# A change to a kernel

A Trainium2 kernel in raw Bass. Each change is traced through the code before it is run; then its result is given, and at the end why.

## The inputs

From the reference program:

~~~python
D_MODEL = 1024
BATCH = 1
SEQ = 512
DEPTH = 2
HEAD_DIM = 64
MLA_HEADS = 8
MLA_NOPE = 64
MLA_ROPE = 32
MLA_V = 64
MLA_Q_LORA = 384
MLA_KV_LORA = 256
ROPE_THETA = 10000.0
SWA_HEADS = 8
SWA_KV_HEADS = 2
SWA_WINDOW = 128
REL_BUCKETS = 32
REL_MAX_DIST = 128
FOX_HEADS = 16
D_FF = 4 * D_MODEL
D_PLE = 256
BLOCK_Q = 128
DN_ALPHA = (2 * DEPTH) ** 0.25
DN_BETA = (8 * DEPTH) ** -0.25
NORM_EPS = 1e-5
NEG_INF = -1e30
N_EVEN = (DEPTH + 1) // 2
N_ODD = DEPTH // 2
EVEN_SPLIT = (MLA_Q_LORA, MLA_KV_LORA, MLA_ROPE, SWA_HEADS * HEAD_DIM,
              SWA_KV_HEADS * HEAD_DIM, SWA_KV_HEADS * HEAD_DIM)
EVEN_IN = MLA_Q_LORA + MLA_KV_LORA + MLA_ROPE + (SWA_HEADS + 2 * SWA_KV_HEADS) * HEAD_DIM
EVEN_MIX = MLA_HEADS * MLA_V + SWA_HEADS * HEAD_DIM
ODD_SPLIT = (FOX_HEADS * HEAD_DIM, FOX_HEADS * HEAD_DIM, FOX_HEADS * HEAD_DIM, FOX_HEADS)
ODD_IN = 3 * FOX_HEADS * HEAD_DIM + FOX_HEADS
ODD_MIX = FOX_HEADS * HEAD_DIM
DEPTH_2 = 1
GLA_HEADS = 4
GLA_DK = 64
def setup_inputs(seed=0):
    out = dict(first_inputs(seed))
    for name, value in second_inputs(seed + 1).items():
        if name != "x":
            out[name + "_2"] = value
    return out
def setup_inputs(seed=0):
    import zlib
    import numpy as np
    out = dict(_drawn_inputs(seed))
    spreads = {}
    factors = {'ev_q_norm': 8.0,
     'ev_kv_norm': 8.0,
     'ev_sinks': 32.602,
     'ple_b_gate': 7.487,
     'b_gate_2': 8.0,
     'gla_norm_g_2': 7.882,
     'norm2_g_2': 4.797,
     'norm_f_g_2': 22.575,
     'rel_bias': 3.003}
    for name, (base, spread) in spreads.items():
        noise = np.random.default_rng([zlib.crc32(name.encode()), seed]).standard_normal(out[name].shape)
        drawn = base * np.exp(spread * noise) if base else spread * noise
        out[name] = __import__('jax').numpy.asarray(drawn.astype(out[name].dtype))
    for name, factor in factors.items():
        out[name] = (out[name] * factor).astype(out[name].dtype)
    return out
~~~

## The kernel

This version passes the check below. Parts that the changes do not touch are left out, as marked.

~~~python
from contextlib import ExitStack
import numpy as np
import concourse.bass as bass
from concourse import mybir
F32 = mybir.dt.float32
F32R = mybir.dt.float32r
ALU = mybir.AluOpType
ACT = mybir.ActivationFunctionType
P = 128
S = 512
T = S // P
D = 1024
KD = D // P
UNIT = 512
CHUNK = 2 * UNIT
RAW = 4
WS = 2
DEPTH = 2
ALPHA = (2 * DEPTH) ** 0.25
LN_EPS, RMS_EPS = 1e-5, 1e-6
BIG = 1e30
HD = 64
MLA_H, SWA_H, FOX_H = 8, 8, 16
ROPE = 32
MLA_SCALE = (HD + ROPE) ** -0.5
Q_LORA, KV_LORA = 384, 256
BUCKETS, MAX_DIST, WINDOW = 32, 128, 128
D_FF, D_FF2 = 4096, 2816
HT_TILES = D_FF // P
PLE_K = 2
GLA_H, DK, DV, GCH = 4, 64, 128, 64
NCH = S // GCH
RANK = 16
GATE_NORM = 16.0
STAGES = [("qs", 4), ("cq", 4), ("ckv", 4), ("uq", 3), ("kn", 1), ("vm", 1), ("out0", 8),
# ... lines 36 to 38 left out
FIRST, CHUNKS = {}, 0
# ... lines 40 to 42 left out
CAUSAL_AT = [0, 128, 384, 768]
WINDOW_AT = [0, 128, 384, 640]
CAUSAL_S = [(0, 0), (2, 0), (0, 128), (1, 0)]
WINDOW_S = [(0, 0), (0, 128), (1, 0), (1, 256)]
CAUSAL_ORDER = [(3, 1), (0, 3), (2, 3), (1, 4)]
WINDOW_ORDER = [(0, 2), (1, 2), (2, 4), (3, 4)]
CAUSAL_T = [0, 512, 1024, 896]
WINDOW_T = [0, 256, 512, 768]
CONST_ALL = 16 * 10
E_FIRST = 7
E_FOX = 13
FOX0 = 16
def kind_of(h):
    return "mla" if h < MLA_H else "swa" if h < FOX0 else "fox"
def block_order(kind):
    return WINDOW_ORDER if kind == "swa" else CAUSAL_ORDER
def item_slot(h):
    return h % 2 if h < MLA_H else h // 2 % 2
def staged_count(h):
    return 2 * (h + 1) if h < MLA_H else 2 * (MLA_H + (h - MLA_H) // 2 + 1)
def swa_head(h):
    j = (h - MLA_H) // 2
    return j + 4 * (h % 2)
def out_tile(h):
    return h // 2 if h < FOX0 else (h - FOX0) // 2
class Order:
    def __init__(self, engine, sem):
        self.engine, self.sem, self.n, self.extra = engine, sem, 0, 0
    def __call__(self, instruction):
        self.n += 1
        instruction.then_inc(self.sem, 1)
        self.engine.wait_ge(self.sem, self.n + self.extra)
    def stand(self):
        self.n += 1
        self.engine.sem_inc(self.sem, 1)
def over_chunks(engine, a, b, body):
    n = (b - a) // RAW
    if n > 1:
        with engine.Fori(0, n) as i:
            for j in range(a, a + RAW):
                body(i, j)
    elif n:
        for j in range(a, a + RAW):
            body(0, j)
    for j in range(a + n * RAW, b):
        body(0, j)
def program(nc, d, out, stop=None):
    ctx = ExitStack()
    with ctx:
        def sb(name, shape, dt=F32, at=ctx):
            return at.enter_context(nc.sbuf_tensor(name, shape, dt))
        def sem(name):
            return ctx.enter_context(nc.semaphore(name))
        X = sb("X", [P, T, D])
        XTH = sb("XTH", [P, KD, S], F32R)
        XTL = sb("XTL", [P, KD, S], F32R)
        RW = sb("RW", [P, RAW, CHUNK])
        WH = sb("WH", [P, WS, CHUNK], F32R)
        WL = sb("WL", [P, WS, CHUNK], F32R)
        IDENT = sb("IDENT", [P, P])
        MASKROW = sb("MASKROW", [P, S])
        CHUNKTRI = sb("CHUNKTRI", [P, P])
        IDENT_R = sb("IDENT_R", [P, P], F32R)
        TRI_R = sb("TRI_R", [P, P], F32R)
        CHUNKTRI_R = sb("CHUNKTRI_R", [P, P], F32R)
        EPS = sb("EPS", [P, 2])
        ONE = sb("ONE", [P, 1])
        MV = sb("MV", [P, T, 2])
        BNS = sb("BNS", [P, T, 12])
        STD = sb("STD", [P, T])
        RSTD = sb("RSTD", [P, T])
        NMR = sb("NMR", [P, T])
        MN = sb("MN", [P, 2, T])
        SM = sb("SM", [P, 2, T])
        ES = sb("ES", [P, T])
        NB = sb("NB", [P, 2, T])
        PS = ctx.enter_context(nc.psum_tensor("PS", [P, 8, S], F32))
        PSF = PS[:, :, :].rearrange("p b n -> p (b n)")
        TRI = MASKROW[:, S - P:S]
        prepare = ExitStack()
        XS = sb("XS", [P, KD, S], at=prepare)
        CQ = sb("CQ", [P, T, Q_LORA + KV_LORA], at=prepare)
        CTH = sb("CTH", [P, 5, S], F32R, at=prepare)
        CTL = sb("CTL", [P, 5, S], F32R, at=prepare)
        ROT = sb("ROT", [P, 4, S], at=prepare)
        ONEHOT = sb("ONEHOT", [BUCKETS + 1, 3 * P], at=prepare)
        REL = sb("REL", [BUCKETS + 1, SWA_H], at=prepare)
        prepare.close()
        attend = ExitStack()
        AQH = sb("AQH", [P, 2, S], F32R, at=attend)
        AQL = sb("AQL", [P, 2, S], F32R, at=attend)
        AKH = sb("AKH", [P, 2, S], F32R, at=attend)
        AKL = sb("AKL", [P, 2, S], F32R, at=attend)
        AVH = sb("AVH", [P, 2, T, P], F32R, at=attend)
        AVL = sb("AVL", [P, 2, T, P], F32R, at=attend)
        PB = sb("PB", [P, 2, 1280], at=attend)
        PTH = sb("PTH", [P, 2, 1280], F32R, at=attend)
        PTL = sb("PTL", [P, 2, 1280], F32R, at=attend)
        BC = sb("BC", [P, 2, S], at=attend)
        first = ExitStack()
        QM = sb("QM", [P, MLA_H, S], at=first)
        KM = sb("KM", [P, MLA_H, S], at=first)
        VM = sb("VM", [P, T, 512], at=first)
        QS = sb("QS", [P, T, S], at=first)
        KS = sb("KS", [P, S], at=first)
        VS = sb("VS", [P, T, P], at=first)
        BIAS = sb("BIAS", [P, SWA_H, 2 * P], at=first)
        ROPET = sb("ROPET", [P, S], at=first)
        GAIN = sb("GAIN", [P, 5], at=first)
        SINK = sb("SINK", [P, SWA_H], at=first)
        NSINK = sb("NSINK", [P, SWA_H], at=first)
        CMV = sb("CMV", [P, 8, 2], at=first)
        CBN = sb("CBN", [P, 8, 6], at=first)
        CSTD = sb("CSTD", [P, 8], at=first)
        CRS = sb("CRS", [P, 8], at=first)
        first.close()
        second = ExitStack()
        QF = sb("QF", [P, KD, S], at=second)
        KF = sb("KF", [P, KD, S], at=second)
        VF = sb("VF", [P, T, D], at=second)
        STEPS = sb("STEPS", [P, 7 * P], at=second)
        SWR = sb("SWR", [P, KD, RANK], at=second)
        SWH = sb("SWH", [P, KD, RANK], F32R, at=second)
        SWL = sb("SWL", [P, KD, RANK], F32R, at=second)
        BF = sb("BF", [P, RANK], at=second)
        LZ = sb("LZ", [P, T * RANK], at=second)
        LA = sb("LA", [P, T * RANK], at=second)
        LF = sb("LF", [P, T * RANK], at=second)
        CC_ROWS = sb("CC_ROWS", [RANK, S], at=second)
        CTOK = sb("CTOK", [P, T, RANK], at=second)
        second.close()
        attend.close()
        dense = ExitStack()
        G = sb("G", [P, 2, D], at=dense)
        BG = sb("BG", [P, D], at=dense)
        Y = sb("Y", [P, 2, D], at=dense)
        HT = sb("HT", [P, HT_TILES, S], at=dense)
        HSH = sb("HSH", [P, 2, S], F32R, at=dense)
        HSL = sb("HSL", [P, 2, S], F32R, at=dense)
        GT = sb("GT", [P, 2, S], at=dense)
# ... lines 183 to 185 left out
        SG = sb("SG", [P, T, S], at=embed)
        ER = sb("ER", [P, PLE_K, S], at=embed)
        EH = sb("EH", [P, PLE_K, S], F32R, at=embed)
        EL = sb("EL", [P, PLE_K, S], F32R, at=embed)
        embed.close()
        third = ExitStack()
        QG = sb("QG", [P, 2, S], at=third)
        KG = sb("KG", [P, 2, S], at=third)
        VH = sb("VH", [P, T, 512], F32R, at=third)
        VL = sb("VL", [P, T, 512], F32R, at=third)
        GG = sb("GG", [P, T, 512], at=third)
        CB = sb("CB", [P, T, S], at=third)
        CW = sb("CW", [P, T, 3], at=third)
        U = sb("U", [P, T, S + 2], at=third)
        CV = sb("CV", [P, T, S], at=third)
        TWR = sb("TWR", [P, KD, RANK], at=third)
        TWH = sb("TWH", [P, KD, RANK], F32R, at=third)
        TWL = sb("TWL", [P, KD, RANK], F32R, at=third)
        PA = sb("PA", [P, T, RANK], at=third)
        PAT = sb("PAT", [32, S], at=third)
        WG = sb("WG", [RANK + 1, 2 * P], at=third)
        GL = sb("GL", [P, T, 2 * P], at=third)
        GA = sb("GA", [P, T, 2 * P], at=third)
        GLH = sb("GLH", [P, T, 2 * P], F32R, at=third)
        GLL = sb("GLL", [P, T, 2 * P], F32R, at=third)
        BT = sb("BT", [P, 2, S], at=third)
        QI = sb("QI", [P, 2, S], at=third)
        KI = sb("KI", [P, 2, S], at=third)
        KK = sb("KK", [P, 2, S], at=third)
        QIH = sb("QIH", [P, 2, P], F32R, at=third)
        QIL = sb("QIL", [P, 2, P], F32R, at=third)
        QEH = sb("QEH", [P, 2, 2, P], F32R, at=third)
        QEL = sb("QEL", [P, 2, 2, P], F32R, at=third)
        KIH = sb("KIH", [P, 2, P], F32R, at=third)
        KIL = sb("KIL", [P, 2, P], F32R, at=third)
        SMF = sb("SMF", [P, 512], at=third)
        SMH = sb("SMH", [P, 512], F32R, at=third)
        SML = sb("SML", [P, 512], F32R, at=third)
        KTH = sb("KTH", [P, 2 * P], F32R, at=third)
        KTL = sb("KTL", [P, 2 * P], F32R, at=third)
        DEC = sb("DEC", [P, 2, NCH], at=third)
        ST = sb("ST", [P, 2, 2 * DV], at=third)
        STH = sb("STH", [P, 2, 2, 2 * DV], F32R, at=third)
        STL = sb("STL", [P, 2, 2, 2 * DV], F32R, at=third)
        GN = sb("GN", [P, DV], at=third)
        OBN = sb("OBN", [P, 16, 6], at=third)
        OMV = sb("OMV", [P, 16, 2], at=third)
        OSTD = sb("OSTD", [P, 16], at=third)
        ORS = sb("ORS", [P, 16], at=third)
        third.close()
        landed = [sem(f"raw_landed{j}") for j in range(RAW)]
        hi_split = sem("hi_split")
        lo_split = sem("lo_split")
        chunk_used = sem("chunk_used")
# ... lines 240 to 242 left out
        bias_out = sem("bias_out")
        bias_stored = sem("bias_stored")
# ... lines 245 to 260 left out
        sunk = sem("sinks_exp")
        expd = sem("exponentials")
        normed = sem("normalised")
        turned = sem("probs_turned")
# ... lines 265 to 269 left out
        bc_landed = [sem(f"bc_landed{j}") for j in range(2)]
# ... lines 271 to 306 left out
        BOUND = [(True, "layer", 0), (True, "layer", 1), (False, None, None), (True, "layer", 2),
                 (True, "layer", 3), (False, "rms", 4), (True, "rms", 5), (True, "rms", 6)]
        NORMS = [b for b in range(8) if BOUND[b][1]]
        def fox_heads(engine, body):
            for h in (FOX0, FOX0 + 1):
                body(h, 0)
            with engine.Fori(0, 3) as r:
                for h in range(FOX0 + 2, FOX0 + 6):
                    body(h, r)
            for h in (FOX0 + 14, FOX0 + 15):
                body(h, 0)
        @block.sync
        def _(sp):
            def load(i, j):
                if j >= RAW:
                    sp.wait_ge(lo_split, j - RAW + 1 + RAW * i)
                sp.dma_start(RW[:, j % RAW, :], d["stream"][RAW * i + j]).then_inc(landed[j % RAW], 16)
# ... lines 324 to 330 left out
            if boundaries > 3:
                def load_row(h, r):
                    if h == FOX0:
                        sp.wait_ge(rows_stored, 16)
                    if h >= FOX0 + 2:
                        sp.wait_ge(masked, 4 * (h - 1) + 16 * r)
                    src = d["gate_rows"][bass.ds(h - FOX0 + 4 * r, 1), :].to_broadcast([P, S])
                    sp.dma_start(BC[:, h % 2, :], src).then_inc(bc_landed[h % 2], 16)
                fox_heads(sp, load_row)
                over_chunks(sp, cut, last, load)
# ... lines 341 to 355 left out
            def cut(i, j):
                pool.wait_ge(landed[j % RAW], 16 * (j // RAW + 1) + 16 * i)
                if j >= WS:
                    pool.wait_ge(chunk_used, j - WS + 1 + RAW * i)
                pool.sem_inc(hi_split, 1)
                pool.tensor_scalar(WH[:, j % WS, :], RW[:, j % RAW, :], 1.0, 1.0,
                                   ALU.mult, ALU.mult).then_inc(hi_split, 1)
                pool.wait_ge(hi_split, 2 * (j + 1) + 2 * RAW * i)
                pool.tensor_tensor(WL[:, j % WS, :], RW[:, j % RAW, :], WH[:, j % WS, :].bitcast(F32),
                                   ALU.subtract).then_inc(lo_split, 1)
            def stage(hi, lo, src, done):
                own(pool.tensor_scalar(hi, src, 1.0, 1.0, ALU.mult, ALU.mult))
                pool.tensor_tensor(lo, src, hi.bitcast(F32), ALU.subtract).then_inc(done, 1)
            def stage_looped(hi, lo, src, done):
                own.stand()
                own(pool.tensor_tensor(hi, src, ONE[:, 0:1].to_broadcast([P, S]), ALU.mult))
                own.stand()
                pool.tensor_tensor(lo, src, hi.bitcast(F32), ALU.subtract).then_inc(done, 1)
            def stage_mla(h):
                s = h % 2
                stage(AQH[0:96, s, :], AQL[0:96, s, :], QM[0:96, h, :], staged)
                stage(AKH[0:96, s, :], AKL[0:96, s, :], KM[0:96, h, :], staged)
            def stage_pair(s, q, k):
                stage(AQH[:, s, :], AQL[:, s, :], q, staged)
                stage(AKH[:, s, :], AKL[:, s, :], k, staged)
            def stage_values(s, v):
                stage(AVH[:, s, :, :], AVL[:, s, :, :], v, vstaged)
# ... lines 383 to 443 left out
        def _(pe):
            def mm(o, a, b, start, stop):
                return pe.matmul(o, a, b, start=start, stop=stop)
            def mm3(o, ah, al, bh, bl, start, stop):
                mm(o, ah, bh, start, False)
                mm(o, ah, bl, False, False)
                return mm(o, al, bh, False, stop)
            def chunk(c, r=0, ready=True):
                if ready:
                    pe.wait_ge(lo_split, c + 1 + r)
            def features(c, bank, r=0, columns=(0, 128, 256, 384), k_tiles=KD):
                for k in range(k_tiles):
                    cc, u = c + k // 2, UNIT * (k % 2)
                    if k % 2 == 0:
                        chunk(cc, r)
                    for m, col in enumerate(columns):
                        w = slice(u + col, u + col + P)
                        x = mm3(PS[:, bank + m, :], WH[:, cc % WS, w], WL[:, cc % WS, w],
                                XTH[:, k, :], XTL[:, k, :], k == 0, k == k_tiles - 1)
                    if k % 2:
                        x.then_inc(chunk_used, 1)
            def tokens(c, bank, h=XTH, l=XTL, k_tiles=KD):
                for k in range(k_tiles):
                    cc, u = c + k // 2, UNIT * (k % 2)
                    if k % 2 == 0:
                        chunk(cc)
                    for t in range(T):
                        ts = slice(t * P, (t + 1) * P)
                        w = slice(u, u + UNIT)
                        x = mm3(PS[:, bank + t, :], h[:, k, ts], l[:, k, ts],
                                WH[:, cc % WS, w], WL[:, cc % WS, w], k == 0, k == k_tiles - 1)
                    if k % 2:
                        x.then_inc(chunk_used, 1)
            def wide(c, r, h, l, first, last):
                chunk(c, r)
                for t in range(T):
                    ts = slice(t * P, (t + 1) * P)
                    for n in range(2):
                        w = slice(UNIT * n, UNIT * (n + 1))
                        x = mm3(PS[:, 2 * t + n, :], h[:, ts], l[:, ts],
                                WH[:, c % WS, w], WL[:, c % WS, w], first, last)
                    if last and t < T - 1:
                        x.then_inc(tile_done, 1)
                x.then_inc(chunk_used, 1)
            def outward(c):
                for k in range(KD):
                    wide(c + k, 0, XTH[:, k, :], XTL[:, k, :], k == 0, k == KD - 1)
            def input_ready(n):
                pe.wait_ge(xt_hi, 4 * n)
                pe.wait_ge(xt_lo, 4 * n)
            def qk(h, r):
                kind, s = kind_of(h), item_slot(h)
                pe.wait_ge(staged, staged_count(h) + (4 * r if h >= FOX0 else 0))
                if h:
                    pe.wait_ge(masked, 4 * h + 16 * r)
                a = 0 if kind == "mla" else HD * (h % 2)
                rows = slice(a, a + (96 if kind == "mla" else HD))
                for i, _ in block_order(kind):
                    k0 = max(0, i - 1) * P if kind == "swa" else 0
                    n = (i + 1) * P - k0
                    bank, col = (WINDOW_S if kind == "swa" else CAUSAL_S)[i]
                    q = slice(i * P, (i + 1) * P)
                    o = PS[:, bank, col:col + n]
                    x = mm3(o, AQH[rows, s, q], AQL[rows, s, q], AKH[rows, s, k0:k0 + n],
                            AKL[rows, s, k0:k0 + n], True, kind != "fox")
                    if kind == "fox":
                        x = mm(PS[:, bank, col + n - P:col + n], IDENT_R[:, :], TRI_R[:, :], False, True)
                    x.then_inc(scored, 1)
            def turn(h, r):
                window = kind_of(h) == "swa"
                pe.wait_ge(normed, h + 1 + 4 * r)
                if h:
                    pe.wait_ge(pt_lo, h + 4 * r)
                at, to = (WINDOW_AT, WINDOW_T) if window else (CAUSAL_AT, CAUSAL_T)
                for i in range(T):
                    k0 = max(0, i - 1) if window else 0
                    for kb in range(k0, i + 1):
                        o = 3 * S + to[kb] + P * (i - kb)
                        p = at[i] + P * (kb - k0)
                        x = pe.transpose(PSF[:, o:o + P], PB[:, h % 2, p:p + P], IDENT[:, :])
                x.then_inc(turned, 1)
            def pv(h, r):
                window = kind_of(h) == "swa"
                s, v, bank = h % 2, h // 2 % 2, 6 + h % 2
                pe.wait_ge(pt_lo, h + 1 + 4 * r)
                pe.wait_ge(vstaged, h // 2 + 1 + 2 * r)
                if h >= 2:
                    pe.wait_ge(o_lo, h - 1 + 4 * r)
                if window:
                    for i in range(T):
                        for kb in range(max(0, i - 1), i + 1):
                            p = slice(WINDOW_T[kb] + P * (i - kb), WINDOW_T[kb] + P * (i - kb + 1))
                            x = mm3(PS[:, bank, i * P:(i + 1) * P], AVH[:, v, kb, :], AVL[:, v, kb, :],
                                    PTH[:, s, p], PTL[:, s, p], kb == max(0, i - 1), kb == i)
                else:
                    for kb in range(T):
                        n = S - kb * P
                        p = slice(CAUSAL_T[kb], CAUSAL_T[kb] + n)
                        x = mm3(PS[:, bank, kb * P:S], AVH[:, v, kb, :], AVL[:, v, kb, :],
                                PTH[:, s, p], PTL[:, s, p], kb == 0, kb == T - 1)
                x.then_inc(o_ready, 1)
            def attend_step(h, r, last):
                if h < last:
                    qk(h + 1, r)
                turn(h, r)
                if h not in (0, FOX0):
                    pv(h - 1, r)
                if h == last:
                    pv(h, r)
            def boundary(b):
                for t in range(T):
                    pe.wait_ge(y_ready, 4 * b + t + 1)
                    src = Y[:, t % 2, :] if BOUND[b][1] == "rms" else X[:, t, :]
                    for k in range(KD):
                        x = pe.transpose(PS[:, 2 * t + k // 4, P * (k % 4):P * (k % 4 + 1)],
                                         src[:, k * P:(k + 1) * P], IDENT[:, :])
                    x.then_inc(x_turned, 1)
            def hidden(c, groups, g0):
                def one(g, r):
                    if g >= 2:
                        pe.wait_ge(relued, g0 + g - 1 + 2 * r)
                    features(c + 4 * g, 4 * (g % 2), 8 * r)
                n = 2 + groups % 2
                for g in range(n):
                    one(g, 0)
                with pe.Fori(0, (groups - n) // 2) as r:
                    one(n, r)
                    one(n + 1, r)
            def down(c, k_tiles, g_done, k0):
                pe.wait_ge(relued, g_done)
                def one(k, r, first, last):
                    pe.wait_ge(hs_ready, k0 + k + 1 + 4 * r)
                    wide(c + k, 4 * r, HSH[:, k % 2, :], HSL[:, k % 2, :], first, last)
# ... lines 577 to 584 left out
            def embedding(c, layer):
                tokens(c, 0)
                pe.wait_ge(emb_ready, layer + 1)
                tokens(c + 4, 4, EH, EL, PLE_K)
                pe.wait_ge(emb_z, 2 * layer + 1)
                tokens(c + 5, 0)
                pe.wait_ge(emb_x, 2 * layer + 1)
                tokens(c + 9, 4, EH, EL, PLE_K)
# ... lines 593 to 657 left out
            tokens(FIRST["vm"], 4, CTH[:, 3:5, :], CTL[:, 3:5, :], 2)
            pe.wait_ge(evac, E_FIRST)
            qk(0, 0)
            for h in range(16):
                attend_step(h, 0, 15)
            def block_end(b, name_out, name_up, name_down, groups, g0, k_tiles, k0):
                outward(FIRST[name_out])
                boundary(b)
                if boundaries == b + 1:
                    return
                input_ready(b + 2)
                hidden(FIRST[name_up], groups, g0)
                down(FIRST[name_down], k_tiles, g0 + groups, k0)
# ... lines 671 to 712 left out
            tokens(chunk0 + 20, 4)
            pe.wait_ge(evac, E_FOX)
            qk(FOX0, 0)
            for h in (FOX0, FOX0 + 1):
                attend_step(h, 0, FOX0 + 15)
            with pe.Fori(0, 3) as r:
                for h in range(FOX0 + 2, FOX0 + 6):
# ... lines 720 to 816 left out
        def _(ve):
            own = Order(ve, ve_own)
            M, A, SUB, MAX, MIN = ALU.mult, ALU.add, ALU.subtract, ALU.max, ALU.min
            def spread(ap, n, at=1):
                shape = list(ap.shape)
                return ap.unsqueeze(at).to_broadcast(shape[:at] + [n] + shape[at:])
# ... lines 823 to 827 left out
            ve.tensor_copy(CHUNKTRI_R[:, :], CHUNKTRI[:, :])
            ve.tensor_scalar(NSINK[:, :], SINK[:, :], -1.0, None, M).then_inc(consts_made, 1)
            for j in range(4):
                w = slice(2 * j, 2 * j + 2)
# ... lines 832 to 883 left out
            ve.wait_ge(chunk_used, FIRST["out0"])
            ve.tensor_copy(VM[:, :, :], PS[:, 4:8, :]).then_inc(evac, 1)
            def mask(h, r):
                kind, s = kind_of(h), h % 2
                if h >= 2:
                    ve.wait_ge(turned, h - 1 + 4 * r)
                if kind == "fox":
                    ve.wait_ge(bc_landed[s], 16 * ((h - FOX0) // 2 + 1) + 32 * r)
                for i, in_bank in block_order(kind):
                    n = min(i + 1, 2) * P if kind == "swa" else (i + 1) * P
                    at = (WINDOW_AT if kind == "swa" else CAUSAL_AT)[i]
                    bank, col = (WINDOW_S if kind == "swa" else CAUSAL_S)[i]
                    init = 3e38
                    if kind == "mla":
                        other = MASKROW[:, S - n:S]
                    elif kind == "swa":
                        g = swa_head(h)
                        other, init = BIAS[:, g, 2 * P - n:2 * P], NSINK[:, g:g + 1]
                    else:
                        other = BC[:, s, 0:n]
                    ve.wait_ge(scored, 4 * h + in_bank + 16 * r)
                    if kind == "fox":
                        own.stand()
                    x = ve.tensor_tensor_reduce(out=PB[:, s, at:at + n], in0=PS[:, bank, col:col + n],
                                                in1=other, scale=1.0, scalar=init, op0=A, op1=MIN,
                                                accum_out=MN[:, s, i:i + 1])
                    if kind == "fox":
                        own(x)
                        cq = CTOK[:, i, bass.ds(h - FOX0 + 4 * r, 1)]
                        x = ve.scalar_tensor_tensor(NB[:, s, i:i + 1], MN[:, s, i:i + 1], cq, cq, SUB, A)
                    x.then_inc(masked, 1)
            def normalise(h, r):
                kind, s = kind_of(h), h % 2
                ve.wait_ge(expd, 4 * (h + 1) + 16 * r)
                if kind == "swa":
                    ve.wait_ge(sunk, h - 7)
                    own(ve.tensor_tensor(SM[:, s, :], SM[:, s, :], ES[:, :], A))
                own(ve.reciprocal(SM[:, s, :], SM[:, s, :]))
                at = (WINDOW_AT + [896]) if kind == "swa" else (CAUSAL_AT + [1280])
                for i in range(T):
                    p = PB[:, s, at[i]:at[i + 1]]
                    x = ve.tensor_scalar(p, p, SM[:, s, i:i + 1], None, M)
                x.then_inc(normed, 1)
            def probs_lo(h, r):
                n = 896 if kind_of(h) == "swa" else 1280
                ve.wait_ge(pt_hi, h + 1 + 4 * r)
                ve.tensor_tensor(PTL[:, h % 2, 0:n], PSF[:, 3 * S:3 * S + n],
                                 PTH[:, h % 2, 0:n].bitcast(F32), SUB).then_inc(pt_lo, 1)
            def out_lo(h, r):
                rows, tile = slice(HD * (h % 2), HD * (h % 2 + 1)), out_tile(h)
                ve.wait_ge(o_hi, h + 1 + 4 * r)
                ve.tensor_tensor(XTL[rows, tile + 2 * r, :], PS[rows, 6 + h % 2, :],
                                 XTH[rows, tile + 2 * r, :].bitcast(F32), SUB).then_inc(o_lo, 1)
            def attend_step(h, r, last):
                normalise(h, r)
                if h < last:
                    mask(h + 1, r)
                probs_lo(h, r)
                if h not in (0, FOX0):
                    out_lo(h - 1, r)
                if h == last:
                    out_lo(h, r)
            mask(0, 0)
            for h in range(16):
                attend_step(h, 0, 15)
            added = [0]
            def boundary(b, end):
# ... lines 951 to 971 left out
                def scale(t):
                    ve.wait_ge(std_ready, 4 * n + t + 1)
                    x = ve.reciprocal(RSTD[:, t:t + 1], STD[:, t:t + 1])
                    if layer:
                        own(x)
                        x = ve.tensor_scalar(NMR[:, t:t + 1], MV[:, t, 0:1], RSTD[:, t:t + 1], -1.0, M, M)
                    x.then_inc(scale_ready, 1)
                def affine(t):
                    ve.wait_ge(centred, 4 * n + t + 1)
                    if t == 0:
                        ve.wait_ge(vec_landed, vecs)
                    y = Y[:, t % 2, :] if kind == "rms" and b < 7 else X[:, t, :]
                    x = ve.tensor_tensor(y, y, G[:, 0, :], M)
                    if layer:
                        own(x)
                        x = ve.tensor_tensor(y, y, G[:, 1, :], A)
                    x.then_inc(y_ready, 1)
# ... lines 989 to 999 left out
            def low(b, t):
                ve.wait_ge(xt_hi, 4 * (b + 1) + t + 1)
                w = slice(t * P, (t + 1) * P)
                src = PSF[:, D * t:D * (t + 1)].rearrange("p (k n) -> p k n", k=KD)
                ve.tensor_tensor(XTL[:, :, w], src, XTH[:, :, w].bitcast(F32), SUB).then_inc(xt_lo, 1)
            def hidden(c, r0):
                with ve.Fori(0, 4) as r:
                    own.extra = 2 * r
                    for g in range(2):
                        ve.wait_ge(chunk_used, c + 4 * (g + 1) + 8 * r)
                        h = HT[:, bass.ds(4 * g + 8 * r, 4), :]
                        ve.tensor_scalar(h, PS[:, 4 * g:4 * g + 4, :], 0.0, None, MAX).then_inc(relued, 1)
                        ve.wait_ge(relued, r0 + g + 1 + 2 * r)
                        own(ve.tensor_tensor(h, h, h, M))
                own.extra = 0
                own.n += 6
            def gated_hidden(c, r0):
                def one(g, bank, r):
                    ve.wait_ge(gated, g + 1 + 2 * r)
                    h = HT[:, bass.ds(2 * g + 4 * r, 2), :]
                    ve.tensor_tensor(h, PS[:, bank + 2:bank + 4, :], GT[:, :, :], M).then_inc(relued, 1)
                one(0, 0, 0)
                with ve.Fori(0, 5) as r:
                    one(1, 4, r)
                    one(2, 0, r)
                ve.wait_ge(relued, r0 + 11)
            def split_hidden(c, k_tiles):
                with ve.Fori(0, k_tiles // 2) as r:
                    own.extra = 2 * r
                    for k in range(2):
                        ve.wait_ge(chunk_used, c + k - 1 + 2 * r)
                        h = HT[:, k + 2 * r, :]
                        own(ve.tensor_copy(HSH[:, k, :], h))
                        ve.tensor_tensor(HSL[:, k, :], h, HSH[:, k, :].bitcast(F32), SUB).then_inc(hs_ready, 1)
                own.extra = 0
                own.n += k_tiles - 2
# ... lines 1036 to 1068 left out
            own(ve.tensor_copy(SWH[:, :, :], SWR[:, :, :]))
            ve.tensor_tensor(SWL[:, :, :], SWR[:, :, :], SWH[:, :, :].bitcast(F32), SUB).then_inc(gates_z, 1)
            ve.wait_ge(gates_logit, 1)
            lz = LZ[:, :].rearrange("p (t h) -> p t h", t=T)
            own(ve.tensor_tensor(lz, PS[:, 4, 0:T * RANK].rearrange("p (t h) -> p t h", t=T),
                                 spread(BF[:, :], T), A))
            ve.scalar_tensor_tensor(LA[:, :], LZ[:, :], -1.0, LZ[:, :], M, MAX).then_inc(gates_z, 1)
            ve.wait_ge(gates_ln, 1)
            ve.scalar_tensor_tensor(LF[:, :], LZ[:, :], 0.0, LA[:, :], MIN, SUB).then_inc(gates_log, 1)
            c = FIRST["fox"]
            ve.wait_ge(chunk_used, c + 4)
# ... lines 1080 to 1082 left out
            ve.wait_ge(gates_sum, 1)
            ve.tensor_copy(CC_ROWS[:, :], PS[0:RANK, 4, :]).then_inc(gates_rows, 1)
            ve.tensor_copy(CTOK[:, :, :].rearrange("p t h -> p (t h)"), PS[:, 5, 0:T * RANK]).then_inc(gates_rows, 1)
            ve.wait_ge(chunk_used, c + 12)
            ve.tensor_copy(KF[:, 0:4, :], PS[:, 0:4, :]).then_inc(evac, 1)
            ve.wait_ge(chunk_used, c + 16)
            ve.tensor_copy(KF[:, 4:8, :], PS[:, 4:8, :]).then_inc(evac, 1)
            for n in range(2):
                ve.wait_ge(chunk_used, c + 20 + 4 * n)
                ve.tensor_copy(VF[:, :, UNIT * n:UNIT * (n + 1)], PS[:, 4 * n:4 * n + 4, :]).then_inc(evac, 1)
            mask(FOX0, 0)
            for h in (FOX0, FOX0 + 1):
                attend_step(h, 0, FOX0 + 15)
            n = own.n
            with ve.Fori(0, 3) as r:
# ... lines 1098 to 1127 left out
            ve.wait_ge(gla_small, 1)
            ve.tensor_copy(PA[:, :, :].rearrange("p t a -> p (t a)"), PS[:, 4, 0:T * RANK]).then_inc(gla_prep, 1)
            ve.wait_ge(gla_small, 2)
            ve.tensor_copy(PAT[0:RANK, :], PS[0:RANK, 5, :]).then_inc(gla_prep, 1)
            ve.wait_ge(chunk_used, c + 4)
            ve.tensor_scalar(QG[:, :, :], PS[:, 0:2, :], DK ** -0.5, None, M)
# ... lines 1134 to 1246 left out
        def _(act):
            own = Order(act, act_own)
            F = ACT
            def load(o, i, done):
                act.dma_start(o, i).then_inc(done, 16)
# ... lines 1252 to 1270 left out
            act.wait_ge(bias_landed, 16)
            act.activation(CSTD[:, :], CMV[:, :, 1], F.Sqrt, bias=EPS[:, 0:1]).then_inc(lat_std, 1)
            for f in range(5):
                act.wait_ge(lat_turned, f + 1)
                act.activation(CTH[:, f, :], PS[:, f, :], F.Copy, scale=GAIN[:, f:f + 1]).then_inc(lat_hi, 1)
            def exps(h, r):
                kind, s = kind_of(h), h % 2
                at = (WINDOW_AT + [896]) if kind == "swa" else (CAUSAL_AT + [1280])
                bias = NB if kind == "fox" else MN
                for done, (i, _) in enumerate(block_order(kind)):
                    act.wait_ge(masked, 4 * h + done + 1 + 16 * r)
                    p = PB[:, s, at[i]:at[i + 1]]
                    act.activation(p, p, F.Exp, bias=bias[:, s, i:i + 1], scale=-1.0,
                                   accum_out=SM[:, s, i:i + 1]).then_inc(expd, 1)
                if kind == "swa":
                    g = swa_head(h)
                    act.activation(ES[:, :], MN[:, s, :], F.Exp, bias=SINK[:, g:g + 1]).then_inc(sunk, 1)
            def probs_hi(h, r):
                n = 896 if kind_of(h) == "swa" else 1280
                act.wait_ge(turned, h + 1 + 4 * r)
                if h >= 2:
                    act.wait_ge(o_ready, h - 1 + 4 * r)
                act.copy(PTH[:, h % 2, 0:n], PSF[:, 3 * S:3 * S + n]).then_inc(pt_hi, 1)
            def out_hi(h, r):
                rows, tile = slice(HD * (h % 2), HD * (h % 2 + 1)), out_tile(h)
                act.wait_ge(o_ready, h + 1 + 4 * r)
                act.copy(XTH[rows, tile + 2 * r, :], PS[rows, 6 + h % 2, :]).then_inc(o_hi, 1)
            def attend_step(h, r, last):
                if h < last:
                    exps(h + 1, r)
                probs_hi(h, r)
                if h not in (0, FOX0):
                    out_hi(h - 1, r)
                if h == last:
                    out_hi(h, r)
            exps(0, 0)
            for h in range(16):
                attend_step(h, 0, 15)
            def vectors(b):
                n = BOUND[b][2]
                load(G[:, 0, :], d["gain_rows"][n:n + 1, :].to_broadcast([P, D]), vec_landed)
                if BOUND[b][1] == "layer":
                    load(G[:, 1, :], d["bias_vecs"][n:n + 1, :].to_broadcast([P, D]), vec_landed)
            def boundary(b):
                add, kind, n = BOUND[b]
                layer = kind == "layer"
                def deviation(t):
                    act.wait_ge(var_ready, 4 * n + t + 1)
                    act.activation(STD[:, t:t + 1], MV[:, t, 1:2], F.Sqrt,
                                   bias=EPS[:, 0 if layer else 1:1 if layer else 2]).then_inc(std_ready, 1)
                def centre(t):
                    act.wait_ge(scale_ready, 4 * n + t + 1)
                    if layer:
                        x = act.activation(X[:, t, :], X[:, t, :], F.Identity, bias=NMR[:, t:t + 1],
                                           scale=RSTD[:, t:t + 1])
                    elif b < 7:
                        if t >= 2:
                            act.wait_ge(x_turned, 4 * b + t - 1)
                        x = act.activation(Y[:, t % 2, :], X[:, t, :], F.Copy, scale=RSTD[:, t:t + 1])
                    else:
                        x = act.activation(X[:, t, :], X[:, t, :], F.Copy, scale=RSTD[:, t:t + 1])
                    x.then_inc(centred, 1)
                def high(t):
                    act.wait_ge(x_turned, 4 * b + t + 1)
                    w = slice(t * P, (t + 1) * P)
                    src = PSF[:, D * t:D * (t + 1)].rearrange("p (k n) -> p k n", k=KD)
                    act.copy(XTH[:, :, w], src).then_inc(xt_hi, 1)
# ... lines 1338 to 1345 left out
            def embedding_inputs(layer, tiles_split):
                act.wait_ge(hs_ready, tiles_split)
                load(ER[:, :, :], d["pt"][layer], gate_landed)
                load(BG[:, :], d["gate_bias"][layer:layer + 1, :].to_broadcast([P, D]), gate_landed)
            def embedding(layer):
                for half in range(2):
                    act.wait_ge(emb_z, 2 * layer + half + 1)
                    act.activation(SG[:, :, :], SG[:, :, :], F.Sigmoid).then_inc(emb_sig, 1)
# ... lines 1354 to 1373 left out
            own(act.activation(LA[:, :], LA[:, :], F.Exp, scale=-1.0))
            act.activation(LA[:, :], LA[:, :], F.Ln, bias=1.0).then_inc(gates_ln, 1)
            act.wait_ge(gates_rows, 1)
            act.dma_start(d["gate_rows"], CC_ROWS[:, :]).then_inc(rows_stored, 16)
            exps(FOX0, 0)
            for h in (FOX0, FOX0 + 1):
                attend_step(h, 0, FOX0 + 15)
            with act.Fori(0, 3) as r:
                for h in range(FOX0 + 2, FOX0 + 6):
# ... lines 1383 to 1409 left out
            own(act.activation(GA[:, :, :], GA[:, :, :], F.Exp, scale=-1.0))
            act.activation(GA[:, :, :], GA[:, :, :], F.Ln, bias=1.0).then_inc(gla_act, 1)
            act.wait_ge(gla_prep, 7)
            ends = BT[:, :, :].rearrange("p f (n c) -> p f n c", c=GCH)[:, :, :, GCH - 1]
            act.activation(QI[:, :, :], BT[:, :, :], F.Exp)
            act.activation(KI[:, :, :], BT[:, :, :], F.Exp, scale=-1.0)
            act.activation(DEC[:, :, :], ends, F.Exp)
            act.activation(KK[:, :, :], KK[:, :, :], F.Exp).then_inc(gla_act, 1)
            act.wait_ge(evac, 16)
            act.activation(GG[:, :, :], GG[:, :, :], F.Silu).then_inc(gla_act, 1)
            act.wait_ge(gla_prep, 8)
            act.copy(XTH[:, 4:8, :], CV[:, :, :]).then_inc(conv_hi, 1)
            act.wait_ge(gla_prep, 9)
            act.activation(OSTD[:, :], OMV[:, :, 1], F.Sqrt, bias=EPS[:, 1:2]).then_inc(gla_act, 1)
            act.wait_ge(gla_pe, 13)
            act.copy(XTH[:, 0:4, :], PS[:, 0:4, :]).then_inc(gla_act, 1)
# ... lines 1426 to 1431 left out
            vectors(7)
            def gate(g, bank, r):
                if g:
                    act.wait_ge(relued, 16 + g + 2 * r)
                act.wait_ge(chunk_used, FIRST["ffn"] + 4 * (g + 1) + 8 * r)
                act.activation(GT[:, :, :], PS[:, bank:bank + 2, :], F.Silu).then_inc(gated, 1)
            gate(0, 0, 0)
            with act.Fori(0, 5) as r:
# ... lines 1440 to 1442 left out
def units(w):
    r, n = w.shape
    return w.reshape(r // P, P, n // UNIT, UNIT).transpose(0, 2, 1, 3)
def by_group(w):
    return units(w).transpose(1, 0, 2, 3).reshape(-1, P, UNIT)
def by_row(w):
    return units(w).reshape(-1, P, UNIT)
# ... lines 1450 to 1465 left out
    def dense(layer):
        up, down = i["w_up"][layer], i["w_down"][layer]
        g, e = i["ple_w_gate"][layer], i["ple_w_proj"][layer]
        out = [by_group(up), by_row(down)]
        for half in range(2):
            w = slice(UNIT * half, UNIT * (half + 1))
            out += [by_group(g[:, w]), by_group(e[:, w])]
        return out
# ... lines 1474 to 1481 left out
def shape_constants():
# ... lines 1483 to 1491 left out
    rope[64:96] = np.tile(np.cos(ang), (2, 1))
# ... lines 1493 to 1504 left out
def kernel(**inputs):
# ... lines 1506 to 1530 left out
    d = {n: nc.dram_tensor(n, a.shape, F32, kind="ExternalInput").ap() for n, a in arrays.items()}
    rows = nc.dram_tensor("bias_rows", (P, SWA_H, 3 * P), F32, kind="Internal").ap()
# ... lines 1533 to 1536 left out
    d["gate_rows"] = nc.dram_tensor("gate_rows", (RANK, S), F32, kind="Internal").ap()
    out = nc.dram_tensor("out", (P, T, D), F32, kind="ExternalOutput").ap()
# ... lines 1539 to 1542 left out
~~~

## The check

Each version is built for the chip and then run in the instruction-level simulator with its race detector on. The run must end, and the outputs must be finite and agree with the reference within bounds. A version can fail by a data race, a semaphore race, a deadlock, NaN or inf, wrong values, a read of memory that it has not written, or a refusal by the build. The simulator fills memory that was never written with NaN and refuses most reads of bytes that still belong to an earlier tile. The race detector takes semaphore waits and drains, with what follows from them, as order. Queue order serves between TensorE's matmuls and transposes, except in the row-tile case below; on another engine it does not order a compute instruction's write after an earlier compute instruction's read, whatever the distance. It also counts as data races, when nothing orders them, two engines on one PSUM bank and 32-partition quadrant, reads included; two matmuls from different row tiles of one tiling mode into one bank and quadrant; and two Pool instructions in which different Q7 cores both read or both write the same 16 partitions, the cores being counted from each operand's start partition. A wait on an engine's compute instruction covers its earlier compute instructions. Most reads of SBUF or PSUM bytes last written under another tensor's name are refused, padding included.

## Change 1, to the kernel above

~~~diff
--- before.py
+++ after.py
@@ -58,6 +58,8 @@
     return WINDOW_ORDER if kind == "swa" else CAUSAL_ORDER
 def item_slot(h):
     return h % 2 if h < MLA_H else h // 2 % 2
+def prob_slots(h):
+    return 3 if h < FOX0 else 4
 def staged_count(h):
     return 2 * (h + 1) if h < MLA_H else 2 * (MLA_H + (h - MLA_H) // 2 + 1)
 def swa_head(h):
@@ -112,10 +114,10 @@
         STD = sb("STD", [P, T])
         RSTD = sb("RSTD", [P, T])
         NMR = sb("NMR", [P, T])
-        MN = sb("MN", [P, 2, T])
-        SM = sb("SM", [P, 2, T])
-        ES = sb("ES", [P, T])
-        NB = sb("NB", [P, 2, T])
+        MN = sb("MN", [P, 4, T])
+        SM = sb("SM", [P, 4, T])
+        ES = sb("ES", [P, 4, T])
+        NB = sb("NB", [P, 4, T])
         PS = ctx.enter_context(nc.psum_tensor("PS", [P, 8, S], F32))
         PSF = PS[:, :, :].rearrange("p b n -> p (b n)")
         TRI = MASKROW[:, S - P:S]
@@ -127,7 +129,18 @@
         ROT = sb("ROT", [P, 4, S], at=prepare)
         ONEHOT = sb("ONEHOT", [BUCKETS + 1, 3 * P], at=prepare)
         REL = sb("REL", [BUCKETS + 1, SWA_H], at=prepare)
+        ROPET = sb("ROPET", [P, S], at=prepare)
         prepare.close()
+        gates = ExitStack()
+        STEPS = sb("STEPS", [P, 7 * P], at=gates)
+        SWR = sb("SWR", [P, KD, RANK], at=gates)
+        SWH = sb("SWH", [P, KD, RANK], F32R, at=gates)
+        SWL = sb("SWL", [P, KD, RANK], F32R, at=gates)
+        BF = sb("BF", [P, RANK], at=gates)
+        LZ = sb("LZ", [P, T * RANK], at=gates)
+        LA = sb("LA", [P, T * RANK], at=gates)
+        LF = sb("LF", [P, T * RANK], at=gates)
+        gates.close()
         attend = ExitStack()
         AQH = sb("AQH", [P, 2, S], F32R, at=attend)
         AQL = sb("AQL", [P, 2, S], F32R, at=attend)
@@ -135,11 +148,10 @@
         AKL = sb("AKL", [P, 2, S], F32R, at=attend)
         AVH = sb("AVH", [P, 2, T, P], F32R, at=attend)
         AVL = sb("AVL", [P, 2, T, P], F32R, at=attend)
-        PB = sb("PB", [P, 2, 1280], at=attend)
         PTH = sb("PTH", [P, 2, 1280], F32R, at=attend)
         PTL = sb("PTL", [P, 2, 1280], F32R, at=attend)
-        BC = sb("BC", [P, 2, S], at=attend)
         first = ExitStack()
+        PB1 = sb("PB1", [P, 3, 1280], at=first)
         QM = sb("QM", [P, MLA_H, S], at=first)
         KM = sb("KM", [P, MLA_H, S], at=first)
         VM = sb("VM", [P, T, 512], at=first)
@@ -147,7 +159,6 @@
         KS = sb("KS", [P, S], at=first)
         VS = sb("VS", [P, T, P], at=first)
         BIAS = sb("BIAS", [P, SWA_H, 2 * P], at=first)
-        ROPET = sb("ROPET", [P, S], at=first)
         GAIN = sb("GAIN", [P, 5], at=first)
         SINK = sb("SINK", [P, SWA_H], at=first)
         NSINK = sb("NSINK", [P, SWA_H], at=first)
@@ -160,14 +171,8 @@
         QF = sb("QF", [P, KD, S], at=second)
         KF = sb("KF", [P, KD, S], at=second)
         VF = sb("VF", [P, T, D], at=second)
-        STEPS = sb("STEPS", [P, 7 * P], at=second)
-        SWR = sb("SWR", [P, KD, RANK], at=second)
-        SWH = sb("SWH", [P, KD, RANK], F32R, at=second)
-        SWL = sb("SWL", [P, KD, RANK], F32R, at=second)
-        BF = sb("BF", [P, RANK], at=second)
-        LZ = sb("LZ", [P, T * RANK], at=second)
-        LA = sb("LA", [P, T * RANK], at=second)
-        LF = sb("LF", [P, T * RANK], at=second)
+        PB2 = sb("PB2", [P, 4, 1280], at=second)
+        BC = sb("BC", [P, 2, S], at=second)
         CC_ROWS = sb("CC_ROWS", [RANK, S], at=second)
         CTOK = sb("CTOK", [P, T, RANK], at=second)
         second.close()
@@ -233,6 +238,8 @@
         OSTD = sb("OSTD", [P, 16], at=third)
         ORS = sb("ORS", [P, 16], at=third)
         third.close()
+        def probs(h):
+            return (PB1 if h < FOX0 else PB2)[:, h % prob_slots(h), :]
         landed = [sem(f"raw_landed{j}") for j in range(RAW)]
         hi_split = sem("hi_split")
         lo_split = sem("lo_split")
@@ -520,7 +527,7 @@
                     for kb in range(k0, i + 1):
                         o = 3 * S + to[kb] + P * (i - kb)
                         p = at[i] + P * (kb - k0)
-                        x = pe.transpose(PSF[:, o:o + P], PB[:, h % 2, p:p + P], IDENT[:, :])
+                        x = pe.transpose(PSF[:, o:o + P], probs(h)[:, p:p + P], IDENT[:, :])
                 x.then_inc(turned, 1)
             def pv(h, r):
                 window = kind_of(h) == "swa"
@@ -543,8 +550,8 @@
                                 PTH[:, s, p], PTL[:, s, p], kb == 0, kb == T - 1)
                 x.then_inc(o_ready, 1)
             def attend_step(h, r, last):
-                if h < last:
-                    qk(h + 1, r)
+                if h + 2 <= last:
+                    qk(h + 2, r)
                 turn(h, r)
                 if h not in (0, FOX0):
                     pv(h - 1, r)
@@ -658,6 +665,7 @@
             tokens(FIRST["vm"], 4, CTH[:, 3:5, :], CTL[:, 3:5, :], 2)
             pe.wait_ge(evac, E_FIRST)
             qk(0, 0)
+            qk(1, 0)
             for h in range(16):
                 attend_step(h, 0, 15)
             def block_end(b, name_out, name_up, name_down, groups, g0, k_tiles, k0):
@@ -713,6 +721,7 @@
             tokens(chunk0 + 20, 4)
             pe.wait_ge(evac, E_FOX)
             qk(FOX0, 0)
+            qk(FOX0 + 1, 0)
             for h in (FOX0, FOX0 + 1):
                 attend_step(h, 0, FOX0 + 15)
             with pe.Fori(0, 3) as r:
@@ -884,11 +893,13 @@
             ve.wait_ge(chunk_used, FIRST["out0"])
             ve.tensor_copy(VM[:, :, :], PS[:, 4:8, :]).then_inc(evac, 1)
             def mask(h, r):
-                kind, s = kind_of(h), h % 2
-                if h >= 2:
-                    ve.wait_ge(turned, h - 1 + 4 * r)
+                kind, s = kind_of(h), h % prob_slots(h)
+                if h >= FOX0 + 4:
+                    ve.wait_ge(turned, h - 3 + 4 * r)
+                elif h >= 3:
+                    ve.wait_ge(turned, min(h - 2, FOX0))
                 if kind == "fox":
-                    ve.wait_ge(bc_landed[s], 16 * ((h - FOX0) // 2 + 1) + 32 * r)
+                    ve.wait_ge(bc_landed[h % 2], 16 * ((h - FOX0) // 2 + 1) + 32 * r)
                 for i, in_bank in block_order(kind):
                     n = min(i + 1, 2) * P if kind == "swa" else (i + 1) * P
                     at = (WINDOW_AT if kind == "swa" else CAUSAL_AT)[i]
@@ -900,11 +911,11 @@
                         g = swa_head(h)
                         other, init = BIAS[:, g, 2 * P - n:2 * P], NSINK[:, g:g + 1]
                     else:
-                        other = BC[:, s, 0:n]
+                        other = BC[:, h % 2, 0:n]
                     ve.wait_ge(scored, 4 * h + in_bank + 16 * r)
                     if kind == "fox":
                         own.stand()
-                    x = ve.tensor_tensor_reduce(out=PB[:, s, at:at + n], in0=PS[:, bank, col:col + n],
+                    x = ve.tensor_tensor_reduce(out=probs(h)[:, at:at + n], in0=PS[:, bank, col:col + n],
                                                 in1=other, scale=1.0, scalar=init, op0=A, op1=MIN,
                                                 accum_out=MN[:, s, i:i + 1])
                     if kind == "fox":
@@ -913,15 +924,15 @@
                         x = ve.scalar_tensor_tensor(NB[:, s, i:i + 1], MN[:, s, i:i + 1], cq, cq, SUB, A)
                     x.then_inc(masked, 1)
             def normalise(h, r):
-                kind, s = kind_of(h), h % 2
+                kind, s = kind_of(h), h % prob_slots(h)
                 ve.wait_ge(expd, 4 * (h + 1) + 16 * r)
                 if kind == "swa":
                     ve.wait_ge(sunk, h - 7)
-                    own(ve.tensor_tensor(SM[:, s, :], SM[:, s, :], ES[:, :], A))
+                    own(ve.tensor_tensor(SM[:, s, :], SM[:, s, :], ES[:, s, :], A))
                 own(ve.reciprocal(SM[:, s, :], SM[:, s, :]))
                 at = (WINDOW_AT + [896]) if kind == "swa" else (CAUSAL_AT + [1280])
                 for i in range(T):
-                    p = PB[:, s, at[i]:at[i + 1]]
+                    p = probs(h)[:, at[i]:at[i + 1]]
                     x = ve.tensor_scalar(p, p, SM[:, s, i:i + 1], None, M)
                 x.then_inc(normed, 1)
             def probs_lo(h, r):
@@ -935,15 +946,18 @@
                 ve.tensor_tensor(XTL[rows, tile + 2 * r, :], PS[rows, 6 + h % 2, :],
                                  XTH[rows, tile + 2 * r, :].bitcast(F32), SUB).then_inc(o_lo, 1)
             def attend_step(h, r, last):
-                normalise(h, r)
                 if h < last:
-                    mask(h + 1, r)
+                    normalise(h + 1, r)
+                if h + 2 <= last:
+                    mask(h + 2, r)
                 probs_lo(h, r)
                 if h not in (0, FOX0):
                     out_lo(h - 1, r)
                 if h == last:
                     out_lo(h, r)
             mask(0, 0)
+            mask(1, 0)
+            normalise(0, 0)
             for h in range(16):
                 attend_step(h, 0, 15)
             added = [0]
@@ -1091,6 +1105,8 @@
                 ve.wait_ge(chunk_used, c + 20 + 4 * n)
                 ve.tensor_copy(VF[:, :, UNIT * n:UNIT * (n + 1)], PS[:, 4 * n:4 * n + 4, :]).then_inc(evac, 1)
             mask(FOX0, 0)
+            mask(FOX0 + 1, 0)
+            normalise(FOX0, 0)
             for h in (FOX0, FOX0 + 1):
                 attend_step(h, 0, FOX0 + 15)
             n = own.n
@@ -1274,17 +1290,17 @@
                 act.wait_ge(lat_turned, f + 1)
                 act.activation(CTH[:, f, :], PS[:, f, :], F.Copy, scale=GAIN[:, f:f + 1]).then_inc(lat_hi, 1)
             def exps(h, r):
-                kind, s = kind_of(h), h % 2
+                kind, s = kind_of(h), h % prob_slots(h)
                 at = (WINDOW_AT + [896]) if kind == "swa" else (CAUSAL_AT + [1280])
                 bias = NB if kind == "fox" else MN
                 for done, (i, _) in enumerate(block_order(kind)):
                     act.wait_ge(masked, 4 * h + done + 1 + 16 * r)
-                    p = PB[:, s, at[i]:at[i + 1]]
+                    p = probs(h)[:, at[i]:at[i + 1]]
                     act.activation(p, p, F.Exp, bias=bias[:, s, i:i + 1], scale=-1.0,
                                    accum_out=SM[:, s, i:i + 1]).then_inc(expd, 1)
                 if kind == "swa":
                     g = swa_head(h)
-                    act.activation(ES[:, :], MN[:, s, :], F.Exp, bias=SINK[:, g:g + 1]).then_inc(sunk, 1)
+                    act.activation(ES[:, s, :], MN[:, s, :], F.Exp, bias=SINK[:, g:g + 1]).then_inc(sunk, 1)
             def probs_hi(h, r):
                 n = 896 if kind_of(h) == "swa" else 1280
                 act.wait_ge(turned, h + 1 + 4 * r)
@@ -1296,14 +1312,15 @@
                 act.wait_ge(o_ready, h + 1 + 4 * r)
                 act.copy(XTH[rows, tile + 2 * r, :], PS[rows, 6 + h % 2, :]).then_inc(o_hi, 1)
             def attend_step(h, r, last):
-                if h < last:
-                    exps(h + 1, r)
                 probs_hi(h, r)
+                if h + 2 <= last:
+                    exps(h + 2, r)
                 if h not in (0, FOX0):
                     out_hi(h - 1, r)
                 if h == last:
                     out_hi(h, r)
             exps(0, 0)
+            exps(1, 0)
             for h in range(16):
                 attend_step(h, 0, 15)
             def vectors(b):
@@ -1376,6 +1393,7 @@
             act.wait_ge(gates_rows, 1)
             act.dma_start(d["gate_rows"], CC_ROWS[:, :]).then_inc(rows_stored, 16)
             exps(FOX0, 0)
+            exps(FOX0 + 1, 0)
             for h in (FOX0, FOX0 + 1):
                 attend_step(h, 0, FOX0 + 15)
             with act.Fori(0, 3) as r:
~~~

### Trace

1. The hunks in order.
- `prob_slots`: 3 for the first sixteen heads, 4 for fox.
- `MN`, `SM`, `ES`, `NB`: four slots.
- `ROPET` moves to `prepare`. `STEPS`, `SWR`, `SWH`, `SWL`, `BF`, `LZ`, `LA`, `LF` move to `gates`, at the attend base.
- `PB` becomes `PB1` (`first`) and `PB2` (`second`); `BC` moves to `second`; `probs(h)` picks a slot.
- PE: transposes read `probs(h)`; `qk` runs two heads ahead, with a second prologue call.
- DVE: new `turned` waits, `normalise` one head ahead, `mask` two ahead, new prologues.
- ACT: slots follow; `probs_hi` precedes `exps(h + 2)`; `exps(1)` and `exps(FOX0 + 1)` join the prologues.

2. Space. Attend is 6*4096 + 2*10240 = 45056 bytes. `PB1` adds 15360 (to 60416), and the rest of `first`, without `ROPET`, is 61440 + 404, so about 122260. `second` is 45056 + 49152 + 20480 + 4096 + 2048 + 256 = 121088. The old `first` reached 59392 + 63488 + 404 = 123284. `third` is about 122896. The fixed tensors are 49152 + 32768 + 4608 + 284, plus 256 for the four statistics tensors, = 87068. The largest sum is 209964 against about 212,800, and the old peak was about 210208. It fits, with about 2,900 bytes left for padding.

3. Overlap of `prepare` with `first`. `XS` 0–16384, `CQ` to 26624, `CTH` to 36864, `CTL` to 47104, `ROT` to 55296, `ONEHOT` and `REL` to 56864, `ROPET` to 58912. `QM` starts at 60416, so preparation results never land on live sources. `PB1` at 45056 covers the end of `CTL`, `ROT`, `ONEHOT`, `REL` and `ROPET`. Can `mask(0, 0)` overwrite a pending read? PE waits `evac` `E_FIRST` before `qk(0, 0)`; the seventh increment is the `VM` copy, so earlier DVE reads are covered. `staged` covers Pool's earlier instructions, and PE's own reads precede `scored`. The mask waits on `scored`, which orders its write after those reads, unless a rope were done after staging starts in left-out Pool lines.

4. Slot reuse, first stage. Head 3 takes slot 0 after `turned >= min(1, 16)`; head 9 waits 7, that is head 6 turned; head 15 waits 13, head 12 turned. Each is `h - 3`, the former owner. That turn waited `normed`, which waited all four `expd` and, for swa, `sunk >= h - 7`. So `PB1`, `MN`, `SM` and `ES` readers are finished. ACT writes the new `SM` only after `masked`. These close.

5. Slot reuse, fox. Heads 16 to 19 take slots 0 to 3 of fresh `PB2`, waiting at most 16, already reached. Head 20 waits 17 (head 16 turned). In the loop the masked head is 20 to 23, slots 0 to 3; at r=1 head 20 means actual head 24 and waits 21; at r=2, h=23 means 31 and waits 28, head 27 turned. Four heads per trip keep the slots fixed. The tail calls for 30 and 31 issue no further mask; 30 still normalises 31, whose mask was issued at h=21, r=2.

6. `BC` still has two slots. `load_row` waits `4 * (h - 1) + 16 * r`, all of head h-2 masked. The mask of 23 at r=2 waits `16*4 + 64` = 128 on parity 1, the eighth odd row, correct. `BC` at 114688 is first written after `rows_stored`, which follows `gates_rows` and `gates_sum`, hence after PE's embedding reads.

7. Deadlock, first trips. PE: qk0, qk1 (`masked` 4), qk2 (8), turn0 (`normed` 1), qk3 (12), turn1 (`normed` 2, `pt_lo` 1), pv0. DVE: mask0, mask1, norm0, norm1, mask2, low0, norm2, mask3 (`turned` 1), low1, out_lo0. ACT: exp0, exp1, high0, exp2, high1, exp3, out_hi0. Norm2 needs exp2, which needs high0, which needs turn0, which needs mask1 and norm0: all earlier. Low1 needs high1, turn1 and low0: available. Out_lo0 needs out_hi0, behind exp3, which needs mask3: earlier. In step 8, norm9 needs exp9, issued by ACT in step 7, and mask10 needs qk10, which needs mask9 and follows pv6. In step 15 only turn15, pv14, pv15 and their copies remain. There is no cycle among these three.

8. Does Pool follow the longer lookahead? `qk(2j)` now precedes turn(2j-2), when `o_ready` is only 2j-3. Staging values of pair j needs 2j-2 if it awaits its old slot. Staging q and k before values is safe: the preceding value pair needs only 2j-4. Values first would hang. The Pool sequence is left out, so the question cannot be settled further.

9. PSUM. Scores use banks 0–2, and `qk(h)` waits `masked` 4h, so the previous scores are all read. Transposes use banks 3–5 behind `pt_lo`; pv uses 6 and 7 behind `o_lo`. In the Trainium skill's "PSUM — Partial Sum Buffer", two engines on one bank and quadrant collide even on reads; `pt_hi` and `o_hi` keep ACT and DVE apart. The fox prologue waits `evac` 13 before bank 0.

10. The `gates` tensors span 5952 bytes, over `AQH`, the start of `AQL`, and inside `G` (8192). PE's reads of `STEPS` end by `gates_sum`, which DVE awaits before it evacuates `KF`; staging that awaits `KF` is therefore later. `G`'s last earlier use is boundary 1's affine, before the embedding. The DMA that fills `STEPS` and `SWR` is in left-out lines: it is ordered if it follows the embedding handshakes. The old `STEPS` bytes overlapped `KS`, so it never loaded during the first attention.

11. `own` counts. A fox mask adds 8 and a normalise 1; each loop body still has four of each, 36, so a per-trip increment of 36 is unchanged. `own.stand()` still follows a waited `own`. Operands are legal: `ES[:, s, :]` and `SM[:, s, :]` are both [P, T], in one quadrant start, and `probs(h)` is a plain SBUF slice.

12. Forecast. No printed line gives a fault. The riskiest new access is the mask writing `PB1` over `ROPET` and `ROT`, closed by `pe.wait_ge(evac, E_FIRST)` together with `staged` and then `scored`. What remains is Pool's value order and the `STEPS` load, both unseen. A pass is the likelier result, with a deadlock or a data race as the remainder.

Verdict before the run: it passes the check (chance of passing: 77 in 100).

### Result

The version passed the check.

## Why change 1 passed

A near version failed with a data race:

~~~text
RaceCondition: Single-core race (core 0)
WRITE(ROT) without proper synchronization with prior op READ(QM) that updates bias_stored to 16, but this WRITE only waited on bias_stored >= 0. The prior op is SDMA packets on HWDGE queue of Activation (qActDynamicHW) engines 0,1,2,3,4,5,6,7,8,9,10,11,12,13,14,15 (#10 on engine 0).
Prior Instruction I-9852 : ACT DMACopy wait:S[bias_out]>=1 out=[dt.float32@bias_rows_set:[[384, 1024], [1, 1], [1, 384]]] in=[dt.float32@QM_set:[[4096, 128], [512, 8], [1, 384]]] queue=qActDynamicHW mode=Copy oob_is_err=True cce_op=AluOpType.bypass single_packet=False ant_dge_precooked=False  update:S[bias_stored]+=16
[cut]
~~~

From that version to this one:

~~~diff
--- before.py
+++ after.py
@@ -152,4 +152,5 @@
         PTL = sb("PTL", [P, 2, 1280], F32R, at=attend)
         first = ExitStack()
+        PB1 = sb("PB1", [P, 3, 1280], at=first)
         QM = sb("QM", [P, MLA_H, S], at=first)
         KM = sb("KM", [P, MLA_H, S], at=first)
@@ -159,5 +160,4 @@
         VS = sb("VS", [P, T, P], at=first)
         BIAS = sb("BIAS", [P, SWA_H, 2 * P], at=first)
-        PB1 = sb("PB1", [P, 3, 1280], at=first)
         GAIN = sb("GAIN", [P, 5], at=first)
         SINK = sb("SINK", [P, SWA_H], at=first)
~~~

`PB` and `BC` leave `attend`, so `attend` ends at 45056 bytes instead of 59392. `ROT` occupies 47104 to 55296 of the same region. A tensor of more than 2048 bytes at the head of `first` therefore lies over `ROT`.

In the near version that was `QM`, at 45056 to 61440. The message shows that `QM` also serves early as scratch: a DMA on the Activation queue, waiting on `bias_out`, copies 384 floats of each of eight rows to `bias_rows` and then raises `bias_stored`. It reads up to byte 60928, across all of `ROT`. The write of `ROT` had only waited for `bias_stored >= 0`, so nothing held it behind that read.

Here `PB1 = sb("PB1", [P, 3, 1280], at=first)` stands before `QM`. Its 15360 bytes move `QM` to 60416, past the end of `prepare` at 58912 (`ROPET` included), so the pair shares no byte. `PB1` takes the overlap instead, and it is first written by `mask(0, 0)`, behind `scored`, which follows `pe.wait_ge(evac, E_FIRST)` and `staged`. In the kernel before the change, `QM` began at 59392, also past `ROT`.

The rule comes from the check and the message: accesses by two instructions to the same bytes, at least one a write and not both by TensorE or both by DMAs, need an order from waits or drains between them. The issuer of the `ROT` write is in left-out lines.

On a chip. No chip run of this version is shown, and a pass in the simulator leaves that open.

The trace in hindsight. The forecast was right. Step 3 decided it: it placed `QM` at 60416, past the end of `prepare`, and let `PB1` take the overlap behind `evac`, `staged` and `scored`. It did not see that `QM` is an early scratch for the bias rows, the access that the near version raced on; its disjoint addresses cover that all the same. Steps 3, 8 and 10 left open the unprinted rope work, Pool's value order and the load of `STEPS` and `SWR`. The pass settles these for the simulator: no hang and no race was reported.

To carry over. When a tensor leaves a shared region and later tensors slide down, recompute which bytes each now shares with the earlier phase, and include early scratch uses of a tensor such as a DMA that reads `QM` before its named contents exist.
